# A change to a kernel

A Trainium2 kernel in raw Bass. Each change is traced through the code before it is run; then its result is given, and at the end why.

## The inputs

From the reference program:

~~~python
D_MODEL = 1024
BATCH = 1
SEQ = 256
DEPTH = 2
GRID_W = 64
CTX_LEN = 256
HEAD_DIM = 64
MIX_WIDTH = D_MODEL
A_HEADS = 6
A_KV = 2
A_WINDOW = 128
A_BLOCK = 128
B_HEADS = 4
B_KV = 2
B_BLOCK = 128
C_HEADS = 6
NA_KH = 8
NA_KW = 16
D_FF = 2816
ROPE_THETA = 10000.0
EPS = 1e-6
N_MOD = 9
NEG = -1e30
KV_WIDTHS = (A_KV, A_KV, B_KV, B_KV, C_HEADS, C_HEADS)
W_IN_COLS = MIX_WIDTH + sum(KV_WIDTHS) * HEAD_DIM
DEPTH_2 = 1
RWKV_HEADS = 8
RWKV_HEAD_DIM = 64
RWKV_DIM = RWKV_HEADS * RWKV_HEAD_DIM
RWKV_W_LORA = 64
RWKV_A_LORA = 64
RWKV_G_LORA = 128
RWKV_GN_EPS = 64e-5
MLA_HEADS = 8
MLA_Q_LORA = 256
MLA_KV_LORA = 128
MLA_NOPE_DIM = 64
MLA_ROPE_DIM = 32
MLA_V_DIM = 64
MLA_DIM = MLA_HEADS * MLA_V_DIM
ROPE_BASE = 10000.0
DIFF_HEADS = 4
DIFF_QK_DIM = 64
DIFF_V_DIM = 2 * DIFF_QK_DIM
DIFF_DIM = DIFF_HEADS * DIFF_V_DIM
REL_BUCKETS = 32
REL_MAX_DISTANCE = 128
CONV_WIDTH = 3
N_BRANCHES = 3
Q_BLOCK = 128
NORM_EPS = 1e-6
MLA_COLS = MLA_Q_LORA + MLA_KV_LORA + MLA_ROPE_DIM
def setup_inputs(seed=0):
    out = dict(first_inputs(seed))
    for name, value in second_inputs(seed + 1).items():
        if name != "x":
            out[name + "_2"] = value
    return out
def setup_inputs(seed=0):
    import zlib
    import numpy as np
    out = dict(_drawn_inputs(seed))
    spreads = {}
    factors = {'norm_ffn1': 8.0,
     'norm_mix': 8.0,
     'q_norm_glob': 8.0,
     'k_norm_glob': 8.0,
     'sink_win': 8.0,
     'rpb_nbr': 8.0,
     'norm_ffn2': 8.0,
     'b_gate_2': 2.699,
     'rwkv_w2_2': 38.654,
     'rwkv_a0_2': 5.447,
     'rwkv_k_k_2': 22.506,
     'rwkv_k_a_2': 3.374,
     'rwkv_ln_w_2': 16.006,
     'rwkv_ln_b_2': 36.051,
     'mla_q_norm_2': 8.0,
     'mla_kv_norm_2': 7.249,
     'diff_subln_2': 12.447,
     'ffn_conv_b_2': 13.861,
     'norm_ffn_2': 5.307}
    for name, (base, spread) in spreads.items():
        noise = np.random.default_rng([zlib.crc32(name.encode()), seed]).standard_normal(out[name].shape)
        drawn = base * np.exp(spread * noise) if base else spread * noise
        out[name] = jnp.asarray(drawn.astype(out[name].dtype))
    for name, factor in factors.items():
        out[name] = (out[name] * factor).astype(out[name].dtype)
    return out
~~~

## The kernel

This version passes the check below. Parts that the changes do not touch are left out, as marked.

~~~python
import numpy as np
import concourse.bass as bass
from concourse import mybir
from concourse.alu_op_type import AluOpType as ALU
F32 = mybir.dt.float32
F32R = mybir.dt.float32r
I32 = mybir.dt.int32
ACT = mybir.ActivationFunctionType
AX = mybir.AxisListType
P = 128
D = 1024
KC = D // P
S = 256
T = 2 * S
FF = 2816
FC = FF // P
L1 = 2
HD = 64
NMOD = 9
EPS = 1e-6
NEG = -1e30
SLAB = KC * 2 * P
NBR_ROWS = 4
NBR_COLS = 64
NBR_DR = 2 * NBR_ROWS - 1
# ... lines 26 to 54 left out
def q_columns():
    base = {"win": 0, "glob": 6 * HD, "nbr": 10 * HD}
    cols = []
# ... lines 58 to 72 left out
class Columns:
    def __init__(self):
        self.at, self.n = {}, 0
# ... lines 76 to 78 left out
def vector_columns():
    v = Columns()
    for l in range(L1):
        v.add(("b_ada", l), NMOD * KC)
    for l in range(L1):
# ... lines 84 to 86 left out
        v.add(("k_gain", l), 1)
        v.add(("sink", l), 6)
    v.add("norm_final", KC)
# ... lines 90 to 95 stand in the diff
        v.add(n, 4)
    v.add("mla_q_norm", 2)
    v.add("mla_kv_norm", 1)
    v.add("subln", 1)
    v.add("norm_ffn_2", KC)
    for j in range(3):
        v.add(("conv_w", j), 2 * FC)
    v.add("conv_b", 2 * FC)
# ... lines 104 to 107 left out
VC = vector_columns()
# ... lines 109 to 122 left out
    c.kept = c.n
# ... lines 124 to 134 left out
def constants():
    t = np.zeros((P, CC.n), np.float32)
    def put(name, a):
        a = np.asarray(a, np.float32)
        t[:, CC.at[name]:CC.at[name] + a.shape[1]] = a
    p = np.arange(P)
    put("ident", np.eye(P))
    put("ones", np.ones((P, P)))
    put("half_ones", (p[:, None] // 64 == p[None, :] // 64))
    put("swap", (p[:, None] == (p[None, :] ^ 32)))
    put("fold", np.stack([(p == 32 * q + s) for q in range(4) for s in range(2)], 1))
    tok = np.arange(S)
    inv = (np.float32(10000.0) ** (-np.arange(16, dtype=np.float32) / np.float32(16))).astype(np.float32)
    ang = np.concatenate([(tok // 64).astype(np.float32)[:, None] * inv,
                          (tok % 64).astype(np.float32)[:, None] * inv], 1)
    put("cos", np.cos(ang).T[p % 32])
    put("sin", np.sin(ang).T[p % 32] * np.where(p % 64 < 32, -1.0, 1.0)[:, None])
    q = np.arange(2 * P).reshape(2, P)
    m = np.where(np.abs(q[:, :, None] - tok[None, None, :]) <= 128, 0.0, NEG)
    put("win_mask", m.transpose(1, 0, 2).reshape(P, 2 * S))
    c = p % 64
    start = np.clip(c - 8, 0, NBR_COLS - 16)[:, None]
    kc = np.arange(NBR_COLS)[None, :]
    put("nbr_mask", np.where((kc >= start) & (kc < start + 16), 0.0, NEG))
    put("causal", np.where(p[:, None] >= p[None, :], 0.0, NEG))
    s, tt = (p % CH)[:, None], np.arange(CH)[None, :]
    lev = [(tt // (2 << n) == s // (2 << n)) & (tt // (1 << n) > s // (1 << n)) for n in range(6)]
    put("level", np.concatenate(lev, 1))
    put("strict", s < tt)
    put("incl", s <= tt)
    put("ident64", s == tt)
    put("eps", np.full((P, 1), EPS))
    put("eps_squared", np.full((P, 1), EPS * EPS))
    put("eps64", np.full((P, 1), HD * EPS))
    put("gn_eps", np.full((P, 1), 64e-5))
    put("sub_eps", np.full((P, 1), 1e-5))
    inv2 = (np.float32(10000.0) ** (-np.arange(0, MR, 2, dtype=np.float32) / np.float32(MR))).astype(np.float32)
    put("inv_freq", inv2[p % 16][:, None])
    put("rope_sign", np.where(p % 32 < 16, -1.0, 1.0)[:, None])
    return t
def bucket_starts():
    n = np.arange(0, 256)
    nf = np.maximum(n, 1).astype(np.float32)
    large = 16 + (np.log(nf / np.float32(16)) / np.float32(np.log(8.0)) * 16).astype(np.int32)
# ... lines 179 to 196 stand in the diff
    at = L1 * ADA_PANELS * P * ADA_TILES * P
    g, j = 0, ADA_FIRST
    for p in out:
# ... lines 200 to 206 stand in the diff
PHASE = {p.name: p for p in PHASES}
def panel_array(name, inp):
    def tiles(w, cols=None):
        w = np.asarray(w)
        if cols is not None:
            w = w[:, cols]
        k, n = w.shape
        return w.reshape(k // P, P, n // P, P).transpose(2, 1, 0, 3)
    def pairs(t):
        n, p, k, c = t.shape
        return t.reshape(n // 2, 2, p, k, c).transpose(0, 2, 1, 3, 4).reshape(n // 2, p, 2 * k, c)
    def wide(w, cols, width):
        w = np.asarray(w)[:, cols]
        n = w.shape[1] // width
        t = w.reshape(KC, P, n, width).transpose(2, 1, 0, 3)
# ... lines 222 to 229 stand in the diff
    if kind in ("down1", "down2"):
        t = tiles(inp[f"w_ffn{kind[4]}_down"][l])
        return t.reshape(KC, P, 2, 11, P).transpose(0, 2, 1, 3, 4).reshape(16, P, 11, P)
    if kind == "in":
        of = dict(zip("qkv", (q_columns(),) + kv_columns()))
        return pairs(tiles(inp["w_in"][l], sum([of[x][P * c:P * c + P] for x, c in IN_TILES], [])))
    if kind == "out":
        t = tiles(np.asarray(inp["w_out"][l])[q_columns(), :])[:, :, ATT, :]
# ... lines 238 to 264 left out
def lay_out(inp):
    stream = np.empty(STREAM_SIZE, np.float32)
    for l in range(L1):
        a = panel_array(("ada", l), inp)
        stream[l * a.size:(l + 1) * a.size].reshape(a.shape)[...] = a
    for p in PHASES:
        a = panel_array(p.name, inp)
# ... lines 272 to 277 stand in the diff
    def put_rows(name, v):
        v = np.asarray(v).reshape(1, -1)
        vec[:, VC.at[name]:VC.at[name] + v.shape[1]] = v
    for l in range(L1):
        put(("b_ada", l), inp["b_ada"][l])
        for n in ("norm_ffn1", "norm_mix", "norm_ffn2"):
            put((n, l), inp[n][l])
        put(("q_gain", l), inp["q_norm_glob"][l], 2)
# ... lines 286 to 300 left out
    def fm(x):
        x = np.asarray(x)
        return x.T.reshape(-1, P, x.shape[0]).transpose(1, 0, 2)
    uq = np.asarray(inp["mla_w_uq_2"][0]).reshape(2, P, MH, MN + MR).transpose(1, 0, 2, 3)
    half = MR // 2
    uq = np.concatenate([uq, uq[..., MN + half:], uq[..., MN:MN + half]], 3)
    ukv = np.asarray(inp["mla_w_ukv_2"][0]).reshape(P, MH, 2, MN).transpose(0, 2, 1, 3)
    small = np.concatenate([
        uq.reshape(P, -1), ukv.reshape(P, -1),
        np.concatenate([np.asarray(inp["rwkv_w2_2"][0]), np.asarray(inp["rwkv_a2_2"][0])], 0),
# ... lines 311 to 317 stand in the diff
        "pos_row": np.ascontiguousarray(np.broadcast_to(pos, (P, S))),
        "pos_col": np.ascontiguousarray(pos.reshape(2, P).T),
    }
# ... lines 321 to 324 left out
class Engine:
    def __init__(self, nc, queue, name):
        self.q, self.sem, self.n, self.seen = queue, nc.alloc_semaphore(name), 0, {}
    def after(self, *marks):
        for m in marks:
            if m is None:
                continue
            if isinstance(m, list):
                self.after(*m)
                continue
            sem, value = m
            if self.seen.get(sem.name, 0) < value:
                self.q.wait_ge(sem, value)
                self.seen[sem.name] = value
    def do(self, instruction):
        self.n += 1
        instruction.then_inc(self.sem, 1)
        return (self.sem, self.n)
    def last(self):
        return (self.sem, self.n) if self.n else None
class Count:
    def __init__(self, base, step=0, reg=None):
        self.base, self.step, self.reg = base, step, reg
    def plus(self, n):
        v = self.base + n
        return v if self.reg is None else self.reg * self.step + v
    def of(self, table):
        v = table[self.base]
        return v if self.reg is None else self.reg * (table[self.base + self.step] - v) + v
    def static(self):
        return self.reg is None
    def times(self, n):
        return Count(self.base * n, self.step * n, self.reg)
class Stream:
    def __init__(self, nc, e, source, buffers):
        self.nc, self.e, self.source = nc, e, source
        self.raw, self.hi, self.lo = buffers
        self.s_raw = [nc.alloc_semaphore(f"panel_loaded_{i}") for i in range(2)]
        self.s_hi = nc.alloc_semaphore("weights_hi_done")
        self.s_lo = nc.alloc_semaphore("weights_lo_done")
        self.s_ada = nc.alloc_semaphore("ada_panel_multiplied")
        self.s_pe = nc.alloc_semaphore("panel_multiplied")
# ... lines 367 to 373 stand in the diff
            self.there.setdefault(kind, []).append(count[slot])
            self.before.setdefault(kind, []).append(held[slot])
            held[slot] = (self.s_ada if kind == "ada" else self.s_lo, n + 1)
        self.s_first = [nc.alloc_semaphore(f"first_ada_panel_loaded_{j}") for j in range(ADA_FIRST)]
        for kind in (self.slot, self.there, self.before):
# ... lines 379 to 387 stand in the diff
        before = self.before[kind][n.base]
        if before is not None:
            values = [b[1] if b else None for b in self.before[kind]]
            sp.wait_ge(before[0], n.of(values))
        at = k.times(size).plus(offset)
        sp.dma_start(self.raw[slot][:, 0:tiles * P], self.source[bass.ds(at, size)].rearrange("(p n) -> p n", p=P))\
            .then_inc(self.s_raw[slot], 16)
    def load_first(self, j, dst):
        size = P * ADA_TILES * P
# ... lines 397 to 421 stand in the diff
        a, v = self.e.A.q, self.e.V.q
        s = Count(ph.first + j.base, j.step, j.reg)
        raw, to, n = self.raw[self.slot["own"][s.base]], s.base % 2, ph.tiles * P
        a.wait_ge(self.s_raw[self.slot["own"][s.base]], s.of(self.there["own"]))
        if not s.static() or s.base >= 2:
            a.wait_ge(self.s_pe, s.plus(-1))
        a.activation(self.hi[to][:, 0:n], raw[:, 0:n], ACT.Copy).then_inc(self.s_hi, 1)
# ... lines 429 to 431 left out
    def split_piece(self, ph, k, piece):
        a, v = self.e.A, self.e.V
        g = ph.first + k
        slot, to, half = self.slot["own"][g], g % 2, ph.tiles * P // 2
        cols = slice(half * (piece // 2), half * (piece // 2) + half)
        if piece == 0:
            a.q.wait_ge(self.s_raw[slot], self.there["own"][g])
            if g >= 2:
                a.q.wait_ge(self.s_pe, g - 1)
            self.first_half = a.do(a.q.activation(self.hi[to][:, cols], self.raw[slot][:, cols], ACT.Copy))
        elif piece == 2:
            a.q.activation(self.hi[to][:, cols], self.raw[slot][:, cols], ACT.Copy).then_inc(self.s_hi, 1)
# ... lines 444 to 455 left out
    def split_hi(self, ph, k, i):
        a, g, cols = self.e.A, ph.first + k, self.quarter(ph, i)
        slot, to = self.slot["own"][g], g % 2
        if i == 0:
            a.q.wait_ge(self.s_raw[slot], self.there["own"][g])
            a.q.wait_ge(self.s_pe, g - 1)
# ... lines 462 to 467 left out
    def split_lo(self, ph, k, i):
        v, g, cols = self.e.V, ph.first + k, self.quarter(ph, i)
        slot, to = self.slot["own"][g], g % 2
# ... lines 471 to 478 left out
    def run(self, name, multiply, evacuate, finish=None, ppg=1, loop=True, second=None, third=None, early=False, ahead=False):
        ph = PHASE[name]
        k = PHASES.index(ph)
        after = PHASES[k + 1] if k + 1 < len(PHASES) else None
# ... lines 483 to 486 left out
        def group(m):
# ... lines 488 to 494 left out
            lag = not m.static() or m.base >= 1
# ... lines 496 to 501 left out
            for part in range(ppg):
                nxt = Count(m.base * ppg + part + 1, m.step * ppg, m.reg)
                if nxt.static() and nxt.base == 1 and early:
                    pass
                elif not nxt.static() or nxt.base < ph.n:
                    self.split(ph, nxt)
# ... lines 508 to 526 stand in the diff
                                                  mybir.EngineType.DVE]) as i:
                for u in range(body):
                    group(Count(2 + u, body, i))
            for m in range(2 + body * rounds, n_groups):
# ... lines 531 to 535 left out
        done = Count(ph.first + ph.n)
        if second:
            second(Count(m - 1), (g0 + m - 1) % 2)
            third(Count(m - 1), (g0 + m - 1) % 2)
        if ahead:
# ... lines 541 to 548 stand in the diff
        if finish:
            finish(Count(m), (g0 + m) % 2, Count(g0 + m))
        self.groups += n_groups
def build(nc, ins, out):
    class e:
        pass
    e.T = Engine(nc, nc.tensor, "pe_done")
    e.A = Engine(nc, nc.scalar, "act_done")
    e.V = Engine(nc, nc.vector, "dve_done")
    e.G = Engine(nc, nc.gpsimd, "pool_done")
# ... lines 559 to 565 stand in the diff
    wlo = [sb(f"wlo{i}", [P, SLAB], F32R) for i in range(2)]
    H_AT = (nc.sbuf_base + 31) // 32 * 32
    h = sb("h", [P, KC, T])
    u_hi = sb("u_hi", [P, KC, T], F32R)
    u_lo = sb("u_lo", [P, KC, T], F32R)
    gates = nc.alloc_sbuf_tensor_at("gates", [P, 3 * KC, T], F32, offset=H_AT)[:, :, S:T]
    sil = [sb(f"sil{i}", [P, T]) for i in range(2)]
    prod = [sb(f"prod{i}", [P, T]) for i in range(2)]
    ssq = sb("ssq", [P, T])
    mod = sb("mod", [P, 2, L1 * NMOD * KC])
    mod_a = sb("mod_a", [P, L1, 3, 2, KC])
    mod_g = sb("mod_g", [P, L1, 3, 2, KC])
    arena_size = FC * T * 4 * 2
    ARENA_AT = (nc.sbuf_base + 31) // 32 * 32
    sb("arena", [P, arena_size // 4])
    bank_pairs = [nc.alloc_psum_tensor(f"bank{i}", [P, 1024], F32) for i in range(4)]
    banks = [bank_pairs[i // 2][:, 512 * (i % 2):512 * (i % 2) + 512] for i in range(8)]
    tables = [None, CC.kept]
    def cst(name, width=P, k=0):
        o = CC.at[name] + k
        if o >= CC.kept:
            return tables[0][:, o - tables[1]:o - tables[1] + width]
# ... lines 588 to 593 stand in the diff
            self.at = 0
        def new(self, name, shape, dt=F32):
            size = int(np.prod(shape[1:])) * 4
            t = nc.alloc_sbuf_tensor_at(name, shape, dt, offset=ARENA_AT + self.at)
            self.at += (size + 31) // 32 * 32
            assert self.at <= arena_size, (name, self.at, arena_size)
            return t
    s_vec, s_const, s_tok = [nc.alloc_semaphore(n) for n in ("vectors_loaded", "constants_loaded", "tokens_loaded")]
    st = Stream(nc, e, ins["stream"], (raw, whi, wlo))
    ar = Arena()
    first_ada = [ar.new(f"first_ada{j}", [P, SLAB]) for j in range(ADA_FIRST)]
    sp = nc.sync
    sp.dma_start(vec[:, :], ins["vec"]).then_inc(s_vec, 16)
    for j in range(2):
        st.load_first(j, first_ada[j][:, :])
    sp.dma_start(h[:, :, :], ins["tokens"]).then_inc(s_tok, 16)
    sp.dma_start(const[:, :], ins["const"][:, 0:CC.kept]).then_inc(s_const, 16)
    for j in range(2, 6):
        st.load_first(j, first_ada[j][:, :])
    st.load("own", Count(0), Count(0), PHASES[0].offset, PHASES[0].tiles)
# ... lines 614 to 619 stand in the diff
    pool = e.G
# ... lines 621 to 627 stand in the diff
            o = (l * 6 + hh) * NBR_DR
            pool.q.dma_start(stage[o:o + NBR_DR, pad:pad + RPB_W],
                             ins["rpb"][l, hh, 7 - (NBR_ROWS - 1):7 + NBR_ROWS, :]).then_inc(s_rpb, 16)
            n_rpb += 16
    pool.q.wait_ge(s_rpb, n_rpb)
    copies = skew[0:NBR_COLS * rows * SKEW].rearrange("(c r n) -> r c n", c=NBR_COLS, r=rows)
    source = stage[:, :].rearrange("r (o n) -> r o n", o=1)
    for i in range(8):
        pool.after((st.s_ada, ADA_FIRST + 2 + i))
        pool.q.dma_start(copies[:, 8 * i:8 * i + 8, :], source.to_broadcast([rows, 8, SKEW])).then_inc(s_rpb, 16)
# ... lines 638 to 645 left out
    s_row = nc.alloc_semaphore("mod_rows_copied")
    s_fold = nc.alloc_semaphore("mod_rows_folded")
    s_mod = nc.alloc_semaphore("mod_biased")
# ... lines 649 to 651 left out
    ada_done = [0]
    def ada_fold(x):
        pe.q.wait_ge(s_row, x.plus(1))
        if not x.static() or x.base >= 1:
            pe.q.wait_ge(s_mod, x.plus(0))
        for c in range(2):
            r = pe.q.matmul(banks[7][:, 8 * c:8 * c + 8], row[:, c * P:(c + 1) * P], cst("fold", 8), start=True, stop=True)
        r.then_inc(s_fold, 1)
        dve.q.wait_ge(s_fold, x.plus(1))
        at_ = x.times(KC).plus(0)
        bias = vec[:, bass.ds(at_ + VC.at[("b_ada", 0)], KC)].rearrange("p (o q c) -> p o q c", o=1, c=2)
# ... lines 663 to 675 stand in the diff
            for q in range(4):
                r = pe.q.matmul(banks[6][32 * q:32 * q + 32, 0:256], csil[:, 2 * k + i, :],
                                weights[:, i * D + q * 256:i * D + q * 256 + 256],
                                start=(k == 0 and i == 0), stop=(k == ADA_PART - 1 and i == 1))
        r.then_inc(st.s_ada, 1)
        if k == ADA_PART - 1:
            dve.q.wait_ge(st.s_ada, j.plus(1))
            if not x.static() or x.base >= 1:
                dve.q.wait_ge(s_fold, x.plus(0))
            dve.q.tensor_copy(row, banks[6][:, 0:256]).then_inc(s_row, 1)
    def ada_last(j):
        if (j + 1) % ADA_PART == 0:
            ada_fold(Count((j + 1) // ADA_PART - 1))
        ada_done[0] = (j + 1) // ADA_PART
    def ada_panels_first(start, end):
        pe.after((s_vec, 16), c_ready)
        for j in range(start, end):
            pe.q.wait_ge(st.s_first[j], 16)
            if j == ADA_PART:
# ... lines 695 to 714 stand in the diff
        dve.after(mods_ready[0])
    s_sq = nc.alloc_semaphore("square_done")
    s_ss = nc.alloc_semaphore("square_added")
# ... lines 718 to 720 left out
    def add_square(c, n, count=None, weighted=None):
# ... lines 722 to 737 left out
    def last_squares(n, marks, count=None, weighted=None, then=None):
# ... lines 739 to 744 left out
        for part, mark in enumerate(marks):
# ... lines 746 to 758 left out
    def norm_scale(n, twice=False, then=None):
# ... lines 760 to 775 left out
        for x in parts:
            pe.after(*(squared if x == 1 and twice else [squared[x]]))
            act.after(pe.do(sums(x, tmp, False, True)))
            r = act.do(act.q.activation(inv[:, x, :], banks[4 + x][:, 0:2], ACT.Sqrt, scale=1.0 / D,
                                        bias=cst("eps_squared" if x == 1 and twice else "eps", 1)))
# ... lines 781 to 801 left out
    def norm(streams, coeff, then, twice=False, rd=None):
        rd = rd or norm_scale(streams * S, twice, then)
        scale_bank = [banks[5 if twice else 4], banks[5]]
        ph = PHASE[then] if then else None
# ... lines 806 to 831 left out
        def narrow_hi(g, par, marks):
            done = []
            for i, (c, s) in enumerate(g):
                act.after(marks[i], free[par])
                B = coeff(c, s)[1]
                done.append(act.do(act.q.activation(u_hi[columns(c, s)], sil[par][:, i * S:i * S + S], ACT.Identity,
                                                    bias=B if B is not None else 0.0)))
            return done
        def narrow_lo(g, par, done):
            for i, (c, s) in enumerate(g):
                dve.after(done[i])
                B = coeff(c, s)[1]
# ... lines 844 to 847 left out
        def wide_hi(g, par, marks):
            act.after(marks[0], free[par])
            for i, (c, s) in enumerate(g):
                A, B = coeff(c, s)
# ... lines 852 to 860 left out
        before = None
        for x, g in enumerate(groups):
# ... lines 863 to 868 left out
            before = (narrow_lo if slim else wide_lo, g, par, done)
# ... lines 870 to 885 left out
    def pair_products(par, slot, x, n, ready=None):
# ... lines 887 to 898 left out
    def tile_of(slot, t, width=P):
# ... lines 900 to 903 left out
    s_sil = nc.alloc_semaphore("gate_activated")
    s_hh = nc.alloc_semaphore("hidden_hi_done")
    s_hl = nc.alloc_semaphore("hidden_lo_done")
# ... lines 907 to 922 left out
    def gate_up(name, n, ready, x, hidden):
        h0 = hidden_count[0]
        first = [ready]
        def multiply(par, part, slot):
            return pair_products(par, slot, x, n, first.pop() if first else None)
        def evacuate(m, par, G, done):
            k = Count(h0 + m.base, m.step, m.reg)
            act.q.wait_ge(st.s_pe, at(done))
            if not G.static() or G.base >= 2:
                act.q.wait_ge(st.s_ev, G.plus(-1))
            act.q.activation(sil[par][:, 0:n], banks[2 * par][:, 0:n], ACT.Silu).then_inc(s_sil, 1)
# ... lines 934 to 938 left out
        st.run(name, multiply, evacuate, finish_hidden(n, hidden, h0), early=name != ("up1", 0), ahead=True)
        hidden_count[0] += FC
    def down(name, n, gates, hidden, then, weight=None):
# ... lines 942 to 952 left out
        def evacuate(m, par, G, done):
            dve.q.wait_ge(st.s_pe, at(done))
# ... lines 955 to 963 left out
        st.run(name, multiply, evacuate, ppg=2, early=True)
# ... lines 965 to 994 left out
    step = top.new("bucket_step", [P, 3 * P])
# ... lines 996 to 998 left out
    top.at = arena_size - MAP_BYTES
    prow = top.new("pos_row", [P, S], I32)
    def bias_map():
        s_pos = nc.alloc_semaphore("positions_loaded")
# ... lines 1003 to 1009 stand in the diff
        z = pool.do(pool.q.tensor_tensor(steps[:, :, 1:NBUCKET], table[:, :, 1:NBUCKET], table[:, :, 0:NBUCKET - 1],
                                     ALU.subtract))
        for qt in range(2):
# ... lines 1013 to 1032 left out
    ada_last(ADA_FIRST - 1)
    mod_scales(0, 0)
    for l in range(L1):
        last = l == L1 - 1
        ready = norm(2, mod_coeff(l, 0), ("up1", l)) if l else norm(2, mod_coeff(l, 0), None, rd=first_scale)
        gate_up(("up1", l), T, ready, u, hidden)
        if l == 0:
# ... lines 1040 to 1049 stand in the diff
        ar = Arena()
        q_at = ARENA_AT + ar.at
        qT = ar.new(f"qT{l}", [P, QCHUNKS, qn])
        k_at = ARENA_AT + ar.at
        kT = ar.new(f"kT{l}", [P, KCHUNKS, T])
        vt = ar.new(f"v{l}", [P, 4, 5 * P])
        tab = ar.new(f"tables{l}", [P, CC.at["causal"] - CC.kept])
# ... lines 1057 to 1067 left out
        s_tab = nc.alloc_semaphore(f"tables_loaded{l}")
        pool.q.dma_start(tab[:, :], ins["const"][:, CC.kept:CC.at["causal"]]).then_inc(s_tab, 16)
        tab_ready = (s_tab, 16)
        s_nbr = nc.alloc_semaphore(f"nbr_bias_loaded{l}")
# ... lines 1072 to 1076 left out
        for half in range(2):
            for hh in range(6):
                o = (l * 6 + hh) * NBR_DR * SKEW + NBR_COLS - 1
                src = skew[o:o + NBR_COLS * pitch].rearrange("(c n) -> c n", n=pitch)[:, 0:NBR_DR * SKEW]
                src = src.rearrange("c (r j) -> c r j", j=SKEW)[:, :, 0:NBR_COLS]
                dst = nbr[64 * half:64 * half + 64, hh, half:half + NBR_DR, :]
                pool.q.dma_start(dst, src).then_inc(s_nbr, 16)
# ... lines 1084 to 1089 stand in the diff
        rms = sb(f"rms{l}", [P, 24])
        half_cols = cst("half_ones").rearrange("p (a b) -> p a b", b=64)[:, :, 0]
        squares = {("q", 3): prod[0], ("q", 4): prod[1], ("k", 1): sil[0]}
        spread = sil[1]
        v_feat, rope_tmp = diag, prod[0][:, 0:S]
        at_tile = {x: i for i, x in enumerate(IN_TILES)}
        in_first, out_first = PHASE[("in", l)].first, PHASE[("out", l)].first
# ... lines 1097 to 1112 left out
        def in_tile(i):
# ... lines 1114 to 1118 left out
            step = 2 if n == T else 4
            for kc in range(KC):
                r = three(bank[:, 0:n], tile_of(g % 2, (i % 2) * KC + kc), chunk_of(u, kc, 0, n), kc == 0, kc == KC - 1)
                if kc == KC - 1 and i % 2 == 1:
                    r.then_inc(st.s_pe, 1)
# ... lines 1124 to 1134 left out
            waiting.append(tile_out(kind, c, n, j, bank, (st.s_pe, g + 1) if i % 2 else half_done))
        def first_tiles():
# ... lines 1137 to 1139 left out
            for kc in range(KC):
                pe.after(ready[kc])
                first = three(places[0][1][:, 0:n[0]], tile_of(in_first % 2, kc), chunk_of(u, kc, 0, n[0]), kc == 0, kc == KC - 1)
# ... lines 1143 to 1146 left out
            second.then_inc(st.s_pe, 1)
# ... lines 1148 to 1181 left out
        def head_sums():
# ... lines 1183 to 1191 left out
            def evacuate():
                act.after(done)
                nq = 2 * (qn // P)
                for x in range(2):
                    q_root = act.do(act.q.activation(rms[:, 8 * x:8 * x + nq], bank[:, 8 * x:8 * x + nq], ACT.Sqrt,
                                                     bias=cst("eps64", 1), scale=1.0))
# ... lines 1198 to 1244 left out
        def out_tile(i):
# ... lines 1246 to 1250 left out
            step = 2 if qn == T else 4
            for k in range(4):
# ... lines 1253 to 1255 left out
                if k == 3 and i % 4 == 3:
                    r.then_inc(st.s_pe, 1)
# ... lines 1258 to 1279 left out
        def flush():
            while waiting:
# ... lines 1282 to 1327 left out
        def scores(i):
            c, stream, qt = units[i]
# ... lines 1330 to 1338 left out
        def exponentials(i):
            c, stream, qt = units[i]
# ... lines 1341 to 1345 left out
            bias = None
            if stream == 0 and kind == "win":
                bias, left = cst("win_mask", S, qt * S).rearrange("p (o n) -> p o n", o=1).to_broadcast([P, 2, S]), b[:, :, 0:S]
                dve.after(tab_ready)
            if stream == 0 and kind == "nbr":
                dve.after(prepared["nbr"])
                first = NBR_DR - NBR_ROWS - 2 * qt
                h0_ = 2 * (c - 5)
                bias = nbr[:, h0_:h0_ + 2, first:first + NBR_ROWS, :].rearrange("p h r c -> p h (r c)")
# ... lines 1355 to 1376 left out
        def normalise(i):
            c, stream, qt = units[i]
# ... lines 1379 to 1388 left out
        def transposes(i, s):
            c, stream, qt = units[i]
# ... lines 1391 to 1407 left out
        def values(i):
            if i % 2 == 0:
                return
            c, stream, _ = units[i]
# ... lines 1412 to 1421 left out
        def split_y(i):
            if i % 2 == 0:
                return
            c, stream, _ = units[i]
            col = slice(stream * S, stream * S + S)
# ... lines 1427 to 1434 left out
        for i in range(len(units) + 4):
            here = min(i, len(units) - 1)
# ... lines 1437 to 1451 left out
                split_y(i - 4)
            fill(1.5 * share)
            if i == len(units):
# ... lines 1455 to 1481 stand in the diff
    act.after((st.s_ev, st.groups))
    pe.after((st.s_ev, st.groups))
    ar = Arena()
# ... lines 1485 to 1488 left out
    s_tab2, s_wag, s_row_pos = [nc.alloc_semaphore(n) for n in ("tables_2_loaded", "w_a_g_loaded", "pos_row_loaded")]
    tab2_ready, wag_ready, pr_ready = (s_tab2, 16), (s_wag, 16), (s_row_pos, 16)
    def second_block_tables():
        sp.wait_ge(*hidden_free)
        sp.dma_start(prow[:, :], ins["pos_row"]).then_inc(s_row_pos, 16)
        sp.dma_start(wag[:, :], ins["small"][:, SM_WA:SM_N]).then_inc(s_wag, 16)
        sp.dma_start(tab[:, :], ins["const"][:, CC.at["causal"]:CC.n]).then_inc(s_tab2, 16)
    first = []
# ... lines 1497 to 1522 left out
    def place(name, shape, at_, dt=F32):
        return nc.alloc_sbuf_tensor_at(name, shape, dt, offset=ARENA_AT + at_)
# ... lines 1525 to 1538 left out
    s_side = nc.alloc_semaphore("side_panel_evacuated")
# ... lines 1540 to 1551 left out
    def side_quarter(n, q):
        name, k = side_list[n]
        g = PHASE[name].first + k
        slot, b = g % 2, q // 2
# ... lines 1556 to 1570 left out
        if q == 3:
            r.then_inc(st.s_pe, 1)
    def side_evac(n):
        name, k = side_list[n]
        act.q.wait_ge(st.s_pe, PHASE[name].first + k + 1)
# ... lines 1576 to 1791 left out
    def part(t, c, k, hp):
# ... lines 1793 to 1873 left out
    for n in range(1, 6):
# ... lines 1875 to 1889 left out
        for t_, first_bank in ((Tm, 2), (TT, 4))[final:]:
            for j in range(2):
                cols = slice(512 * j, 512 * j + 512)
# ... lines 1893 to 1903 left out
    s_small = nc.alloc_semaphore("uq_ukv_loaded")
    pool.after(tmt, mt_copied, level_added)
    pool.q.dma_start(smalls[:, :], ins["small"][:, 0:SM_WA]).then_inc(s_small, 16)
# ... lines 1907 to 2008 left out
    def group_norm():
# ... lines 2010 to 2014 left out
        for i in range(2):
            cols = slice(512 * i, 512 * i + 512)
# ... lines 2017 to 2058 left out
    def causal_attention(name, units, score, prepare, n_maps, pv, stat, free, probs, probs_t, twin, before):
# ... lines 2060 to 2071 left out
        def exponentials(i):
# ... lines 2073 to 2079 left out
            for m in range(n_maps):
# ... lines 2081 to 2084 left out
                ex = act.do(act.q.activation(probs[i % N_PROBS][:, m, 0:nk], bank[:, 0:nk], ACT.Exp, bias=st_[:, m:m + 1],
                                             accum_out=st_[:, 2 + m:3 + m]))
# ... lines 2087 to 2204 left out
    def diff_norm():
# ... lines 2206 to 2216 left out
        rows = diff_squares[:, :, :].rearrange("p c (t f) -> p (c t) f", f=P)
# ... lines 2218 to 2278 left out
    s_br = nc.alloc_semaphore("branch_merged")
# ... lines 2280 to 2288 left out
    s_gate = nc.alloc_semaphore("gate_activated_2")
    def branch_evac(m, par, G, done):
        c = m.base
        act.q.activation(by_branch[:, :, c, :], by_branch[:, :, c, :], ACT.Sigmoid).then_inc(s_gate, 1)
        dve.q.wait_ge(st.s_pe, at(done))
# ... lines 2294 to 2309 left out
    def wo_evac(m, par, G, done):
        dve.q.wait_ge(st.s_pe, at(done))
# ... lines 2312 to 2331 left out
    s_cu, s_cv, s_tap, s_cs, s_cp = [nc.alloc_semaphore(n) for n in (
        "conv_in_copied", "conv_last_tap", "conv_tap", "conv_gate_activated", "conv_product")]
    h0 = hidden_count[0]
# ... lines 2335 to 2341 stand in the diff
            act.q.wait_ge(s_tap, m.times(4).plus(-4))
            act.q.wait_ge(s_cp, m.plus(-1))
        for b in range(2):
            act.q.activation(cu[par][:, b, 2:S + 2], banks[2 * par + b][:, 0:S], ACT.Copy)
        for b in range(2):
            r = act.q.activation(cv[par][:, b, :], banks[2 * par + b][:, 0:S], ACT.Identity,
                                 scale=vdyn(("conv_w", 2), m, b), bias=vdyn("conv_b", m, b))
        r.then_inc(st.s_ev, 1)
        dve.q.wait_ge(st.s_ev, G.plus(1))
        for tap in (1, 0):
            for b in range(2):
                if tap == 0:
                    dve.q.wait_ge(s_tap, m.times(4).plus(1 + b))
# ... lines 2355 to 2357 left out
    def up_product(m, par):
        act.q.wait_ge(s_tap, m.times(4).plus(3))
        act.q.activation(sil[par][:, 0:S], cv[par][:, 0, :], ACT.Silu).then_inc(s_cs, 1)
        dve.q.wait_ge(s_cs, m.plus(1))
        dve.q.wait_ge(s_tap, m.times(4).plus(4))
        if not m.static() or m.base >= 2:
            dve.q.wait_ge(s_hh, Count(h0 + m.base, m.step, m.reg).plus(-1))
# ... lines 2365 to 2383 left out
    def down2_evac(m, par, G, done):
        dve.q.wait_ge(st.s_pe, at(done))
# ... lines 2386 to 2391 left out
        add_square(at(m), S, count=k)
# ... lines 2393 to 2397 left out
    s_out = nc.alloc_semaphore("result_stored")
# ... lines 2399 to 2403 left out
def kernel(**inputs):
# ... lines 2405 to 2408 left out
    ins = {k[3:]: nc.dram_tensor(k, a.shape, mybir.dt.from_np(a.dtype), kind="ExternalInput").ap()
# ... lines 2410 to 2415 left out
~~~

## The check

Each version is built for the chip and then run in the instruction-level simulator with its race detector on. The run must end, and the outputs must be finite and agree with the reference within bounds. A version can fail by a data race, a semaphore race, a deadlock, NaN or inf, wrong values, a read of memory that it has not written, or a refusal by the build. The simulator fills memory that was never written with NaN and refuses most reads of bytes that still belong to an earlier tile. The race detector takes semaphore waits and drains, with what follows from them, as order. Queue order serves between TensorE's matmuls and transposes, except in the row-tile case below; on another engine it does not order a compute instruction's write after an earlier compute instruction's read, whatever the distance. It also counts as data races, when nothing orders them, two engines on one PSUM bank and 32-partition quadrant, reads included; two matmuls from different row tiles of one tiling mode into one bank and quadrant; and two Pool instructions in which different Q7 cores both read or both write the same 16 partitions, the cores being counted from each operand's start partition. A wait on an engine's compute instruction covers its earlier compute instructions. Most reads of SBUF or PSUM bytes last written under another tensor's name are refused, padding included.

## Change 1, to the kernel above

~~~diff
--- before.py
+++ after.py
@@ -90,6 +90,7 @@
     v.add("c", KC)
     v.add("c_ctx", KC)
     v.add("norm_mix_2", KC)
+    v.kept = v.n
     v.add("b_gate_2", 3 * KC)
     v.add("mu", 14)
     for n in ("w0", "a0", "k_k", "k_a", "r_k", "ln_w", "ln_b"):
@@ -179,18 +180,23 @@
     b = np.where(n < 16, n, np.minimum(large, NBUCKET - 1))
     return [int(n[b >= k][0]) for k in range(1, NBUCKET)]
 class Phase:
-    def __init__(self, name, n, tiles, mod=0):
-        self.name, self.n, self.tiles, self.mod = name, n, tiles, mod
+    def __init__(self, name, n, tiles, ada=()):
+        self.name, self.n, self.tiles, self.ada = name, n, tiles, tuple(ada)
+    def ada_below(self, k):
+        return sum(a < k for a in self.ada)
 ADA_TILES = 16
 ADA_PANELS = 36
 ADA_FIRST = 8
 ADA_PART = 4
+UP_BODY = 4
 def phases():
     out = []
     for l in range(L1):
-        m = 1 - l
-        out += [Phase(("up1", l), FC, 16, FC * m), Phase(("down1", l), 16, 11, 14 * m), Phase(("in", l), 9, 16),
-                Phase(("out", l), 4, 16), Phase(("up2", l), FC, 16, FC * m), Phase(("down2", l), 16, 11, 6 * m)]
+        up = [k for k in range(1, FC) if k % UP_BODY or k >= FC - 4]
+        down = range(0, 14, 2)
+        out += [Phase(("up1", l), FC, 16, up[:len(up) - l]), Phase(("down1", l), 16, 11, () if l else down), Phase(("in", l), 9, 16),
+                Phase(("out", l), 4, 16), Phase(("up2", l), FC, 16, () if l else up),
+                Phase(("down2", l), 16, 11, () if l else down)]
     out += [Phase("rwkv_in", 7, 16), Phase("diff_in", 6, 16), Phase("mla_in", 2, 16),
             Phase("gate_in", 12, 16), Phase("branch", 8, 12), Phase("w_o", 4, 16),
             Phase("up_2", FC, 16), Phase("down_2", 16, 11)]
@@ -200,7 +206,7 @@
         p.offset, p.first, p.first_ada = at, g, j
         at += p.n * P * p.tiles * P
         g += p.n
-        j += p.mod
+        j += len(p.ada)
     assert j == L1 * ADA_PANELS
     return out, at
 PHASES, STREAM_SIZE = phases()
@@ -222,8 +228,10 @@
         return t.reshape(n, P, KC * width // P, P)
     kind, l = name if isinstance(name, tuple) else (name, 0)
     if kind == "ada":
-        w = np.asarray(inp["w_ada"][l]).reshape(ADA_PART, 2, P, NMOD, D)
-        return w.transpose(3, 0, 2, 1, 4).reshape(ADA_PANELS, P, ADA_TILES, P)
+        w = np.asarray(inp["w_ada"][l])
+        rows = w.reshape(ADA_PART, 2, P, NMOD, D).transpose(3, 0, 2, 1, 4).reshape(ADA_PANELS, P, ADA_TILES, P)
+        cols = w.reshape(D, ADA_PANELS, 2, P).transpose(1, 3, 2, 0).reshape(ADA_PANELS, P, ADA_TILES, P)
+        return np.concatenate([rows[:ADA_FIRST], cols[ADA_FIRST:]], 0) if l == 0 else cols
     if kind in ("up1", "up2"):
         f = "ffn" + kind[2]
         return np.concatenate([tiles(inp[f"w_{f}_gate"][l]), tiles(inp[f"w_{f}_up"][l])], 2)
@@ -272,6 +280,7 @@
         assert a.shape == (p.n, P, p.tiles, P), (p.name, a.shape)
         stream[p.offset:p.offset + a.size].reshape(a.shape)[...] = a
     vec = np.zeros((P, VC.n), np.float32)
+    c_rows = np.stack([np.asarray(inp[n]).reshape(-1) for n in ("c", "c_ctx")])
     def put(name, v, repeat=1):
         v = np.tile(np.asarray(v).reshape(-1), repeat).reshape(-1, P).T
         vec[:, VC.at[name]:VC.at[name] + v.shape[1]] = v
@@ -311,7 +320,9 @@
         np.asarray(inp["rwkv_g2_2"][0])], 1)
     pos = np.asarray(inp["positions_2"]).reshape(-1).astype(np.int32, copy=False)
     return {
-        "stream": stream, "vec": vec, "const": constants(),
+        "stream": stream, "vec": np.ascontiguousarray(vec[:, :VC.kept]), "const": constants(),
+        "vec_2": np.ascontiguousarray(vec[:, VC.kept:]),
+        "c_rows": np.ascontiguousarray(np.broadcast_to(c_rows, (P, 2, D))),
         "tokens": np.concatenate([fm(inp["x"][0]), fm(inp["ctx"][0])], 2),
         "rpb": np.ascontiguousarray(inp["rpb_nbr"]),
         "small": np.ascontiguousarray(small),
@@ -367,7 +378,7 @@
         self.s_ev = nc.alloc_semaphore("group_evacuated")
         self.groups = 0
         self.slot, self.there, self.before = {}, {}, {}
-        held, count = [None, None], [0, 0]
+        held, count = [None, (self.s_ada, ADA_FIRST)], [0, 0]
         def place(kind, n, slot):
             count[slot] += 16
             self.slot.setdefault(kind, []).append(slot)
@@ -379,9 +390,9 @@
             kind["ada"] = [None] * ADA_FIRST
         for ph in PHASES:
             for k in range(ph.n):
-                place("own", ph.first + k, 0 if k < ph.mod else k % 2)
-                if k < ph.mod:
-                    place("ada", ph.first_ada + k, 1)
+                place("own", ph.first + k, 0 if ph.ada else k % 2)
+                if k in ph.ada:
+                    place("ada", ph.first_ada + ph.ada_below(k), 1)
     def load(self, kind, n, k, offset, tiles):
         sp, size = self.nc.sync, P * tiles * P
         slot = self.slot[kind][n.base]
@@ -397,25 +408,36 @@
         self.nc.sync.dma_start(dst, self.source[j * size:(j + 1) * size].rearrange("(p n) -> p n", p=P))\
             .then_inc(self.s_first[j], 16)
     def load_rest(self, second_block):
+        def ada_panel(ph, k, step):
+            if k.base in ph.ada:
+                j = Count(ph.first_ada + ph.ada_below(k.base), step, k.reg)
+                self.load("ada", j, j, 0, ADA_TILES)
+        before = None
         for ph in PHASES:
+            body = UP_BODY if ph.ada and ph.n == FC else 2
+            step = ph.ada_below(2 + body) - ph.ada_below(2)
             def panel(k):
                 if ph is not PHASES[0] or not k.static() or k.base > 0:
                     self.load("own", Count(ph.first + k.base, k.step, k.reg), k, ph.offset, ph.tiles)
-                if k.base < ph.mod:
-                    j = Count(ph.first_ada + k.base, k.step, k.reg)
-                    self.load("ada", j, j, 0, ADA_TILES)
-            lead = 2 if ph.mod in (0, ph.n) else ph.mod + 2
-            loops = (ph.n - lead) // 2 if ph.n >= 6 else 0
+                if k.base > 0:
+                    ada_panel(ph, Count(k.base - 1, k.step, k.reg), step)
+                elif before is not None:
+                    ada_panel(before, Count(before.n - 1), 0)
+            lead = min(ph.n, 2 + (body > 2))
+            loops = (ph.n - lead) // body if ph.n >= 6 else 0
+            while any((k - 1 in ph.ada) != (k - 1 - body in ph.ada) for k in range(lead + body, lead + body * loops)):
+                loops -= 1
             for k in range(lead if loops else ph.n):
                 panel(Count(k))
             if ph.name == "rwkv_in":
                 second_block()
             if loops:
                 with self.nc.sync.Fori(0, loops) as i:
-                    for k in range(2):
-                        panel(Count(lead + k, 2, i))
-                for k in range(lead + 2 * loops, ph.n):
+                    for k in range(body):
+                        panel(Count(lead + k, body, i))
+                for k in range(lead + body * loops, ph.n):
                     panel(Count(k))
+            before = ph
     def panels_done(self, name):
         return PHASE[name].first + PHASE[name].n
     def split(self, ph, j):
@@ -508,19 +530,21 @@
                 elif after is not None:
                     self.split(after, Count(0))
                 panel = Count(ph.first + m.base * ppg + part, m.step * ppg, m.reg)
-                if m.base * ppg + part < ph.mod:
-                    j = Count(ph.first_ada + m.base * ppg + part, m.step * ppg, m.reg)
-                    self.ada(j, lag or part > 0)
                 pe.wait_ge(self.s_lo, panel.plus(1))
                 if part == 0 and (not G.static() or G.base >= 2):
                     pe.wait_ge(self.s_ev, G.plus(-1))
                 multiply(par, part, panel.base % 2).then_inc(self.s_pe, 1)
             if lag and finish:
                 finish(prev, 1 - par, prevG)
-        body = ADA_PART if ph.mod == ph.n and ppg == 1 else 2
+            if m.base == 1 and name in self.rows:
+                self.rows[name]()
+            for k in range(m.base * ppg, m.base * ppg + ppg):
+                if k in ph.ada:
+                    self.ada(Count(ph.first_ada + ph.ada_below(k), step, m.reg))
+        body = UP_BODY if ph.ada and ppg == 1 else 2
         rounds = (n_groups - 4) // body
-        alike = ph.mod <= 2 * ppg or ph.mod >= (2 + body * rounds) * ppg
-        if loop and rounds >= 2 and alike:
+        step = ph.ada_below((2 + body) * ppg) - ph.ada_below(2 * ppg)
+        if loop and rounds >= 2:
             for m in range(2):
                 group(Count(m))
             with self.nc.Fori(0, rounds, engines=[mybir.EngineType.PE, mybir.EngineType.Activation,
@@ -541,8 +565,6 @@
             for piece in (0, 1, 2, 3):
                 self.split_piece(after, 1, piece)
         evacuate(Count(m), (g0 + m) % 2, Count(g0 + m), done)
-        if ph.mod:
-            self.ada_last(ph.first_ada + ph.mod - 1)
         if second:
             second(Count(m), (g0 + m) % 2)
             third(Count(m), (g0 + m) % 2)
@@ -559,7 +581,10 @@
     pe, act, dve = e.T, e.A, e.V
     def sb(name, shape, dt=F32):
         return nc.alloc_sbuf_tensor(name, shape, dt)
-    vec = sb("vec", [P, VC.n])
+    vec = sb("vec", [P, VC.kept])
+    c_row_at = (nc.sbuf_base + 31) // 32 * 32
+    c_row = sb("c_row", [P, D])
+    vec_2 = nc.alloc_sbuf_tensor_at("vec_2", [P, VC.n - VC.kept], F32, offset=c_row_at)
     const = sb("const", [P, CC.kept])
     raw = [sb(f"raw{i}", [P, SLAB]) for i in range(2)]
     whi = [sb(f"whi{i}", [P, SLAB], F32R) for i in range(2)]
@@ -588,6 +613,8 @@
         return const[:, o:o + width]
     def vcol(name, k=0, width=1):
         o = VC.at[name] + k
+        if o >= VC.kept:
+            return vec_2[:, o - VC.kept:o - VC.kept + width]
         return vec[:, o:o + width]
     class Arena:
         def __init__(self):
@@ -614,6 +641,7 @@
     for j in range(6, ADA_FIRST):
         st.load_first(j, first_ada[j][:, :])
     loaded = [(s_vec, 16), (s_const, 16), (s_tok, 16)]
+    s_vec2 = nc.alloc_semaphore("vectors_2_loaded")
     s_rpb = nc.alloc_semaphore("rpb_moved")
     rows = L1 * 6 * NBR_DR
     skew = nc.dram_tensor("skew", [(NBR_COLS + 1) * rows * SKEW], F32, kind="Internal").ap()
@@ -621,7 +649,11 @@
     stage = sb("rpb_rows", [rows, SKEW])
     pad = (SKEW - 2) // 2 + 1 - RPB_W // 2 - 1
     zeroed = pool.do(pool.q.memset(stage[:, :], 0.0))
+    s_rows = nc.alloc_semaphore("c_rows_loaded")
+    c_ctx_row = nc.alloc_sbuf_tensor_at("c_ctx_row", [P, D], F32, offset=ARENA_AT + arena_size - 4 * D)
     pool.after(zeroed, (st.s_ada, ADA_FIRST))
+    pool.q.dma_start(c_row[:, :], ins["c_rows"][:, 0, :]).then_inc(s_rows, 16)
+    pool.q.dma_start(c_ctx_row[:, :], ins["c_rows"][:, 1, :]).then_inc(s_rows, 16)
     n_rpb = 0
     for l in range(L1):
         for hh in range(6):
@@ -663,13 +695,9 @@
         dve.q.tensor_tensor(mod[:, :, bass.ds(at_, KC)].rearrange("p s (q c) -> p s q c", c=2),
                             banks[7][:, 0:16].rearrange("p (c q s) -> p s q c", c=2, q=4),
                             bias.to_broadcast([P, 2, 4, 2]), ALU.add).then_inc(s_mod, 1)
-    def ada_panel(j, weights=None):
+    def ada_panel(j, weights):
         k = j.base % ADA_PART
         x = Count(j.base // ADA_PART, j.step // ADA_PART, j.reg)
-        if weights is None:
-            slot = st.slot["ada"][j.base]
-            weights = raw[slot]
-            pe.q.wait_ge(st.s_raw[slot], j.of(st.there["ada"]))
         if k == 0 and x.base > ada_done[0]:
             ada_fold(Count(x.base - 1, x.step, x.reg))
         for i in range(2):
@@ -695,20 +723,53 @@
                 pe.after((s_const, 16))
                 dve.after((s_vec, 16))
             ada_panel(Count(j), first_ada[j])
-    st.ada, st.ada_last = (lambda j, fold: ada_panel(j)), ada_last
+    c_ctx_psum, unread = bank_pairs[3][:, :], bank_pairs[2][:, :]
+    s_unread = nc.alloc_semaphore("unread_product_written")
+    def ada_dots(j):
+        slot = st.slot["ada"][j.base]
+        dve.q.wait_ge(st.s_raw[slot], j.of(st.there["ada"]))
+        for c in range(2):
+            if j.base > ADA_FIRST or c:
+                dve.q.wait_ge(s_unread, j.times(2).plus(c - 2 * ADA_FIRST))
+            w = raw[slot][:, c * D:(c + 1) * D]
+            for s, (rows, product) in enumerate(((c_row[:, :], unread), (c_ctx_psum, w))):
+                col = j.times(2).plus(c)
+                to = mod[:, s, col:col + 1] if j.static() else mod[:, s, bass.ds(col, 1)]
+                r = dve.q.scalar_tensor_tensor(out=product, in0=w, scalar=1.0, in1=rows, op0=ALU.mult, op1=ALU.mult,
+                                               accum_out=to)
+                if s == 0:
+                    r.then_inc(s_unread, 1)
+        r.then_inc(st.s_ada, 1)
+    def rows_first():
+        act.after((s_rows, 32), (s_mod, 2))
+        act.do(act.q.activation(c_row[:, :], c_row[:, :], ACT.Silu))
+        dve.after(act.do(act.q.activation(c_ctx_psum, c_ctx_row[:, :], ACT.Silu)))
+    def rows_again():
+        act.after((s_rows, 48))
+        dve.after(act.do(act.q.activation(c_ctx_psum, c_ctx_row[:, :], ACT.Silu)))
+    st.ada, st.rows = ada_dots, {("up1", 0): rows_first, ("up2", 0): rows_again}
     mods_ready = [None]
+    def mod_biased(l, x, n):
+        o = l * NMOD + x
+        if o < ADA_FIRST // ADA_PART:
+            dve.after((s_mod, ADA_FIRST // ADA_PART))
+            return
+        dve.after((st.s_ada, ADA_PART * (o + n)))
+        here = mod[:, :, o * KC:(o + n) * KC]
+        bias = vcol(("b_ada", l), x * KC, n * KC).rearrange("p (o k) -> p o k", o=1)
+        dve.after(dve.do(dve.q.tensor_tensor(here, here, bias.to_broadcast([P, 2, n * KC]), ALU.add)))
     def mod_part(l, x, s):
         o = (l * NMOD + x) * KC
         return mod[:, s, o:o + KC]
     def mod_scales(l, n):
-        dve.after((s_mod, ada_done[0]))
+        mod_biased(l, 3 * n, 2)
         for s in range(2):
             name = ("norm_ffn1", "norm_mix", "norm_ffn2")[n]
             mods_ready[0] = dve.do(dve.q.scalar_tensor_tensor(
                 out=mod_a[:, l, n, s, :], in0=mod_part(l, 3 * n + 1, s), scalar=1.0, in1=vcol((name, l), 0, KC),
                 op0=ALU.add, op1=ALU.mult))
     def mod_gates(l, n):
-        dve.after((s_mod, ada_done[0]))
+        mod_biased(l, 3 * n + 2, 1)
         for s in range(2):
             mods_ready[0] = dve.do(dve.q.tensor_scalar(mod_g[:, l, n, s, :], mod_part(l, 3 * n + 2, s),
                                                        1.0 if n == 1 else 0.5, None, ALU.mult))
@@ -1003,7 +1064,7 @@
         pool.after(loaded, pool.last())
         pool.q.dma_start(prow[:, :], ins["pos_row"]).then_inc(s_pos, 16)
         pool.q.dma_start(pcol[:, :], ins["pos_col"]).then_inc(s_pos, 16)
-        pool.after((s_pos, 32), (st.s_pe, PHASE[("out", L1 - 1)].first + 2))
+        pool.after((s_pos, 32), (s_vec2, 16), (st.s_pe, PHASE[("out", L1 - 1)].first + 2))
         table = vcol("rel_bias", 0, NBUCKET * DH).rearrange("p (h b) -> p h b", h=DH)
         pool.after(pool.do(pool.q.tensor_copy(bucket[:, 0:S], prow[:, :])))
         pool.after(pool.do(pool.q.tensor_copy(pcolf[:, :], pcol[:, :])))
@@ -1040,10 +1101,13 @@
             mod_gates(0, 0)
             mod_scales(0, 1)
             mod_gates(0, 1)
+        else:
+            mod_gates(1, 1)
+            mod_scales(1, 2)
+            mod_gates(1, 2)
         down(("down1", l), T, mod_gate(l, 0), hidden, ("in", l))
         if l == 0:
             mod_scales(0, 2)
-            mod_gates(0, 2)
         ready = norm(2, mod_coeff(l, 1), ("in", l))
         qn = S if last else T
         streams_q = qn // S
@@ -1084,6 +1148,8 @@
                 n_nbr += 16
         nbr_loaded = (s_nbr, n_nbr)
         if last:
+            pool.after((st.s_ada, L1 * ADA_PANELS))
+            pool.q.dma_start(vec_2[:, :], ins["vec_2"]).then_inc(s_vec2, 16)
             map_ready = bias_map()
         neg_sink = sb(f"neg_sink{l}", [P, 6])
         stat = sb(f"stat{l}", [P, 3, 4, 2])
@@ -1455,27 +1521,30 @@
                 root_table()
         for _ in work:
             pass
+        if l == 0:
+            pool.after((st.s_pe, PHASE[("out", l)].first + PHASE[("out", l)].n))
+            pool.q.dma_start(c_ctx_row[:, :], ins["c_rows"][:, 1, :]).then_inc(s_rows, 16)
         streams = 1 if last else 2
         ready = norm(streams, mod_coeff(l, 2), ("up2", l))
         hid = hidden_s if last else hidden
         gate_up(("up2", l), streams * S, ready, u, hid)
         if l == 0:
-            for n in range(2):
-                mod_scales(1, n)
+            mod_gates(0, 2)
+            mod_scales(1, 0)
             mod_gates(1, 0)
-            mod_gates(1, 1)
         if last:
             both_gains = sb("both_gains", [P, KC])
             dve.do(dve.q.tensor_tensor(both_gains[:, :], vcol("norm_final", 0, KC), vcol("norm_mix_2", 0, KC), ALU.mult))
         down(("down2", l), streams * S, mod_gate(l, 2), hid, "rwkv_in" if last else ("up1", 1), "norm_final" if last else None)
         if l == 0:
-            mod_scales(1, 2)
-            mod_gates(1, 2)
+            mod_scales(1, 1)
     def scaled_rows(gain, rd, chunks=range(KC)):
         dve.after(*rd)
         return [dve.do(dve.q.scalar_tensor_tensor(out=h[:, c, 0:S], in0=h[:, c, 0:S], scalar=vcol(gain, c),
                                                   in1=banks[4][:, 0:S], op0=ALU.mult, op1=ALU.mult))
                 for c in chunks]
+    for engine in (pe, act, dve):
+        engine.after((s_vec2, 16))
     hidden_free = (st.s_pe, PHASE[("down2", L1 - 1)].first + 16)
     ready = norm(1, lambda c, s: (both_gains[:, c:c + 1], None), "rwkv_in", twice=True)
     dve.after((st.s_ev, st.groups))
@@ -2335,7 +2404,8 @@
     first.append(ready)
     def vdyn(name, m, b):
         o = VC.at[name] + b * FC + m.base
-        return vec[:, o:o + 1] if m.static() else vec[:, bass.ds(m.reg * m.step + o, 1)]
+        o -= VC.kept
+        return vec_2[:, o:o + 1] if m.static() else vec_2[:, bass.ds(m.reg * m.step + o, 1)]
     def up_evac(m, par, G, done):
         act.q.wait_ge(st.s_pe, at(done))
         if not m.static() or m.base >= 2:
~~~

### Trace

1. Hunks in order.
 - `v.kept` splits the vector table into `vec` and `vec_2`.
 - `Phase` takes a list of panel positions. The "up" lists skip multiples of `UP_BODY` below 18; "down" uses 0, 2, …, 12.
 - The "ada" panels from 8 on are laid out by column. `c_rows` and `vec_2` are new inputs.
 - `held` starts slot 1 with `(s_ada, 8)`. `place` and `load_rest` follow the lists, loading modulation panel k after own panel k+1.
 - `run` calls `self.ada` at the end of a group and `self.rows` at m=1, and drops `ada_last`.
 - `c_row`/`vec_2` alias one address. `c_ctx_row` takes the last 4 KiB of the arena. Pool DMAs count on `s_rows`.
 - `ada_dots` replaces PE matmuls with VectorE `scalar_tensor_tensor` plus accumulator, on bank pairs 2 and 3, `raw[1]`, `mod`, `s_unread`, `s_ada`.
 - `mod_biased` adds biases; the `mod_scales`/`mod_gates` calls move. `s_vec2` waits and `vdyn` follow.

2. Do the panel counts add up? Up lists: 1..21 without 4, 8, 12, 16 gives 17. Down gives 7. The phases take 17+7+17+7+16 = 64, and 8+64 = 72 = `L1 * ADA_PANELS`. The assertion holds.

3. Do the PE/ACT/DVE loops match these lists? For up, rounds = (22-4)//4 = 4, covering groups 2..17. The body 2,3,4,5 has panels at 2,3,5; `step` = `ada_below(6)-ada_below(2)` = 4-1 = 3. First trip: indices 9,10,11; last trip (14,15,17): 18,19,20; the tail 18..21 gives 21..24. For down, groups 2..5 hold k=4..11 with one panel each at 4,6,8,10 and `step` 2 over a body of two. These agree.

4. Does the SP loop agree? Up: `lead` 3, body 4, loops 4, covering k=3..18 with modulation k-1 = 2..17, the same pattern. Down: lead 2, loops 7, but k=15 has 14 outside the list while 12 is inside, so loops drops to 6; k=14,15 are then static. Semaphore tables come from `place`, whose per-slot order is the same: slot 1 holds only modulation panels in these phases, slot 0 the own ones.

5. Could the loads deadlock? Own panel k+1 waits on `s_lo` for panel k, and modulation k follows it. Group k issues the split of k+1 before the dots of k, and the dots wait only for `raw[1]` and, through `s_unread`, for VectorE's own earlier products. For k=21 the load follows the next phase's first own panel, which the last group splits through `self.split(after, Count(0))` before its dots. The order is consistent on SP and DVE.

6. Are modulation values ready when `mod_biased` waits? After up1 of layer 0, `s_ada` reaches 25; the largest wait is `mod_gates(0, 1)`, 4·6 = 24. After down1, 32 against 4·8 = 32. After up2, 49 against 48. After down2, 56 against 56. After up1 of layer 1, 72 against 72. Every wait is reachable.

7. Who writes `c_row` and `c_ctx_psum` first? Pool loads both rows to `s_rows` 32. `rows_first` waits for 32 and `(s_mod, 2)`, then ACT writes `c_row` in place and banks 6,7; DVE waits for the later ACT mark, which covers the earlier. `s_mod` 2 covers the fold reads of bank 7, and through the fold wait the copy of bank 6. The late load into `c_ctx_row` raises `s_rows` to 48, which `rows_again` waits for. The arena tenants of attention are partly in left-out lines. `hidden` chunks 20 and 21 come later in DVE order, after DVE waited for ACT's read.

8. Are operands legal? The two products have in0 in SBUF and in1 either in SBUF from partition 0 or in PSUM. Only one tensor input is PSUM, within the rule in the Trainium skill's PSUM page. The fp32 outputs into PSUM are 4-byte.

9. Is `unread` ordered from one dot to the next? `if j.base > ADA_FIRST or c:` waits `s_unread` at 2j+c-16: for (8,1), 1; for (9,0), 2; for (10,1), 5. Each is the number of earlier s=0 products, so the write into banks 4,5 follows the previous one's completion.

10. Is `raw[1]` ordered inside one pair (j, c)? The pairs are `((c_row[:, :], unread), (c_ctx_psum, w))`. With s=0 the instruction has `in0=w`, `out=unread`; with s=1 it has `in0=w`, `out=w`. So s=1 writes the 1024 columns that s=0 reads. Between them on DVE stands only `r.then_inc(s_unread, 1)`, an increment, and no wait. The next wait on `s_unread` is at the top of the following c, after the s=1 write. Take j=8, c=0: no `s_unread` wait at all; s=0 reads `raw[1][:, 0:1024]`, s=1 writes the same bytes. At j=8, c=1 the wait for 1 covers only c=0's product, and columns 1024..2047 repeat the case.

11. Can something else order that write after the read? The check's detector does not take VectorE's queue order for a write after an earlier read. The Trainium skill's VectorE page says the pipeline flush after an op is a start gap and no data-visibility fence. The wait on `s_raw` precedes both instructions. The s=1 input `c_ctx_psum` brings no wait. No explicit drain is printed. The pair is therefore unordered on every trip, 64 panels by two halves.

12. Reuse of `raw[1]` by the next load waits on `s_ada`, incremented by the last s=1 product, which covers the earlier instructions. That place is ordered. `vec_2` is loaded by Pool after `(st.s_ada, 72)`, so after the last read of `c_row`; PE, ACT and DVE then wait for `s_vec2`.

13. Weighing: counts, loops, loads and banks agree as printed. The one fault is the in-place product over `w` right after another DVE instruction read it. It is met at the first streamed modulation panel, in group 1 of up1, on every schedule, and the values would likely be right, so the forecast is a data race.

Verdict before the run: it fails with a data race (chance of passing: 27 in 100).

### Result

The version passed the check. It also gave the right result on a Trainium2 chip.

## Why change 1 passed

A near version deadlocked:

~~~text
DeadlockException: Deadlock detected!
simulate(): machine quiescent with 25 timeline(s) still parked — deadlock:
  core 0 I-17924: parked on SemWait { wait: SyncWait { sync_type: semaphore, id: 110, ant_name: Some("weights_lo_done"), wait_mode: sem_ge_imm, wait_value: Some(91), wait_reg: None }, receive_overhead_ns: 0 }
  core 0 I-6216: parked on SemWait { wait: SyncWait { sync_type: semaphore, id: 111, ant_name: Some("ada_panel_multiplied"), wait_mode: sem_ge_imm, wait_value: Some(56), wait_reg: None }, receive_overhead_ns: 7 }
[cut]
~~~

From that version to this one:

~~~diff
--- before.py
+++ after.py
@@ -195,7 +195,7 @@
         up = [k for k in range(1, FC) if k % UP_BODY or k >= FC - 4]
         down = range(0, 14, 2)
-        out += [Phase(("up1", l), FC, 16, up), Phase(("down1", l), 16, 11, () if l else down), Phase(("in", l), 9, 16),
+        out += [Phase(("up1", l), FC, 16, up[:len(up) - l]), Phase(("down1", l), 16, 11, () if l else down), Phase(("in", l), 9, 16),
                 Phase(("out", l), 4, 16), Phase(("up2", l), FC, 16, () if l else up),
-                Phase(("down2", l), 16, 11, () if l else down[:-1])]
+                Phase(("down2", l), 16, 11, () if l else down)]
     out += [Phase("rwkv_in", 7, 16), Phase("diff_in", 6, 16), Phase("mla_in", 2, 16),
             Phase("gate_in", 12, 16), Phase("branch", 8, 12), Phase("w_o", 4, 16),
~~~

The place most easily broken is the balance between the modulation panels a phase carries and the `s_ada` value awaited after it. `mod_biased` waits for `ADA_PART * (o + n)`. For `mod_scales(1, 1)`, called after layer 0's down2, that is 4·(9+3+2) = 56. The first 8 panels plus 17 + 7 + 17 + 7 give exactly 56, because `Phase(("down2", l), 16, 11, () if l else down)` keeps all seven positions.

In the near version `down[:-1]` left six, so the count stood at 55 and the 56th panel lay in group 1 of `("up1", 1)`. Its VectorE work is issued only after this wait. The message fits: I-6216 is parked on `ada_panel_multiplied` at 56. I-17924 waits for `weights_lo_done` at 91, that is own panel 90, k=1 of that phase, whose first panel is 89. Its low split needs VectorE; the message does not name the engine of either instruction. The rule comes from the code: a queue must not wait for an increment that it issues only later. `up[:len(up) - l]` drops one panel there, so the total stays 64.

The in-place product over `w` also passed, in the simulator and on the chip. The Trainium skill's VectorE page counts an op with an accumulator output as two instructions, so an accumulator read stands between the two products. Whether this is what satisfied the detector is not shown by any run; by the check's own words, distance alone does not order a write after an earlier read.

The trace in hindsight. Step 13 built the forecast on steps 10 and 11, and the run did not bear it out. Step 10 says that between the two products "stands only `r.then_inc(s_unread, 1)`". It treats each `scalar_tensor_tensor` as one instruction. The Trainium skill's VectorE page splits such an op into the main instruction and an accumulator read. Step 11 then took the absence of a printed wait or drain as proof of a race. The certainty "on every schedule" was unfounded: the run reported no race for this pair.

Step 6 reached the decisive place and its recount holds: 25 against 24, 32 against 32, 49 against 48, 56 against 56, 72 against 72. It did not remark that three of these have no slack, so that moving a single panel past one of those three waits hangs VectorE. The loop counts of steps 2 to 4 also recount correctly. The second product named as a fault is in the passing version unchanged.

To carry over. When work that raises a semaphore is redistributed over phases, recount the increments issued before each later wait on the same queue; an exact match passes and one short deadlocks. For back-to-back VectorE ops with an accumulator output, distance alone, the accumulator read included, does not order a write after an earlier read in the check; a wait or an explicit drain does.
